# Hi/lo halves of the activations stored in one tile, and the split-precision products of the seven-product FFN path issued as two matmuls instead of three

A Trainium2 kernel in Tile, reviewed for correctness before it was run.

## The reference

~~~python
import math
import jax, jax.numpy as jnp
from jax import lax
import numpy as np
D_MODEL = 1024
BATCH = 1
SEQ = 512
DEPTH = 2
HEAD_DIM = 64
ATTN_Q_HEADS = D_MODEL // (2 * HEAD_DIM)
ATTN_KV_HEADS = max(1, ATTN_Q_HEADS // 4)
RET_HEADS = D_MODEL // (2 * HEAD_DIM)
ATTN_WIDTH = ATTN_Q_HEADS * HEAD_DIM
KV_WIDTH = ATTN_KV_HEADS * HEAD_DIM
RET_WIDTH = RET_HEADS * HEAD_DIM
MIX_WIDTH = ATTN_WIDTH + RET_WIDTH
IN_SPLITS = (ATTN_WIDTH,
             ATTN_WIDTH + KV_WIDTH,
             ATTN_WIDTH + 2 * KV_WIDTH,
             ATTN_WIDTH + 2 * KV_WIDTH + RET_WIDTH,
             ATTN_WIDTH + 2 * KV_WIDTH + 2 * RET_WIDTH,
             ATTN_WIDTH + 2 * KV_WIDTH + 3 * RET_WIDTH)
IN_WIDTH = ATTN_WIDTH + 2 * KV_WIDTH + 4 * RET_WIDTH
WINDOW = 128
ATTN_BLOCK = 128
RET_CHUNK = 128
ROPE_THETA = 10000.0
RET_THETA = 10000.0
D_FF = ((8 * D_MODEL // 3 + 127) // 128) * 128
LN_EPS = 1e-5
GN_EPS = 1e-6
DEEPNORM_ALPHA = (2 * DEPTH) ** 0.25
DEEPNORM_BETA = (8 * DEPTH) ** -0.25
kernel_name = "hybrid_swa_sink_retention_macaron_deepnorm"
def layer_norm(x, g, b):
    xf = x.astype(jnp.float32)
    mu = jnp.mean(xf, axis=-1, keepdims=True)
    var = jnp.mean(jnp.square(xf - mu), axis=-1, keepdims=True)
    return ((xf - mu) * lax.rsqrt(var + LN_EPS)).astype(x.dtype) * g + b
def swiglu_ffn(x, w_gu, w_down):
    a, u = jnp.split(x @ w_gu, 2, axis=-1)
    return (jax.nn.silu(a) * u) @ w_down
def rope_tables(seq):
    pos = jnp.arange(seq, dtype=jnp.float32)
    inv_freq = ROPE_THETA ** (-jnp.arange(0, HEAD_DIM, 2, dtype=jnp.float32) / HEAD_DIM)
    ang = pos[:, None] * inv_freq[None, :]
    return jnp.cos(ang), jnp.sin(ang)
def retention_rotation_tables(seq):
    pos = jnp.arange(seq, dtype=jnp.float32)
    ang_freq = 1.0 / (RET_THETA ** jnp.linspace(0.0, 1.0, HEAD_DIM // 2, dtype=jnp.float32))
    ang = pos[:, None] * ang_freq[None, :]
    return jnp.cos(ang), jnp.sin(ang)
def apply_rope(x, cos, sin):
    c = cos[:, None, :].astype(x.dtype)
    s = sin[:, None, :].astype(x.dtype)
    x1, x2 = jnp.split(x, 2, axis=-1)
    return jnp.concatenate([x1 * c - x2 * s, x2 * c + x1 * s], axis=-1)
def apply_pair_rotation(x, cos, sin):
    c = cos[:, None, :].astype(x.dtype)
    s = sin[:, None, :].astype(x.dtype)
    xe = x[..., 0::2]
    xo = x[..., 1::2]
    return jnp.stack([xe * c - xo * s, xo * c + xe * s], axis=-1).reshape(x.shape)
def sliding_window_sink_attention(q, k, v, sinks):
    B, S, Hq, D = q.shape
    Hkv = k.shape[2]
    G = Hq // Hkv
    C = ATTN_BLOCK
    N = S // C
    qb = (q * (HEAD_DIM ** -0.5)).reshape(B, N, C, Hkv, G, D)
    def with_prev_block(t):
        tb = t.reshape(B, N, C, Hkv, D)
        prev = jnp.pad(tb, ((0, 0), (1, 0), (0, 0), (0, 0), (0, 0)))[:, :-1]
        return jnp.concatenate([prev, tb], axis=2)
    kk = with_prev_block(k)
    vv = with_prev_block(v)
    s = jnp.einsum('bnqhgd,bnkhd->bnhgqk', qb, kk).astype(jnp.float32)
    q_idx = jnp.arange(C)[:, None]
    k_rel = jnp.arange(2 * C)[None, :] - C
    rel = q_idx - k_rel
    band = (rel >= 0) & (rel < WINDOW)
    valid = (jnp.arange(N)[:, None] * C + k_rel) >= 0
    mask = band[None, :, :] & valid[:, None, :]
    s = jnp.where(mask[None, :, None, None, :, :], s, -jnp.inf)
    sink = sinks.astype(jnp.float32).reshape(Hkv, G)[None, None, :, :, None, None]
    m = jnp.maximum(jnp.max(s, axis=-1, keepdims=True), sink)
    p = jnp.exp(s - m)
    denom = jnp.sum(p, axis=-1, keepdims=True) + jnp.exp(sink - m)
    o = jnp.einsum('bnhgqk,bnkhd->bnqhgd', (p / denom).astype(v.dtype), vv)
    return o.reshape(B, S, Hq * D)
def multiscale_retention(q, k, v, gate):
    B, S, H, D = q.shape
    C = RET_CHUNK
    N = S // C
    log_gamma = jnp.log1p(-jnp.exp2(-5.0 - jnp.arange(H, dtype=jnp.float32)))
    idx = jnp.arange(C, dtype=jnp.float32)
    diff = idx[:, None] - idx[None, :]
    decay = jnp.where(diff[None] >= 0,
                      jnp.exp(jnp.maximum(diff, 0.0)[None] * log_gamma[:, None, None]), 0.0)
    w_k = jnp.exp((C - 1.0 - idx)[None, :] * log_gamma[:, None])
    w_q = jnp.exp((idx + 1.0)[None, :] * log_gamma[:, None])
    g_chunk = jnp.exp(C * log_gamma)
    qc = q.reshape(B, N, C, H, D)
    kc = k.reshape(B, N, C, H, D)
    vc = v.reshape(B, N, C, H, D)
    scores = jnp.einsum('bnihd,bnjhd->bnhij', qc, kc) * decay
    intra = jnp.einsum('bnhij,bnjhe->bnihe', scores, vc)
    kv = jnp.einsum('bnjhd,hj,bnjhe->bnhde', kc, w_k, vc)
    def step(state, kv_n):
        return state * g_chunk[None, :, None, None] + kv_n, state
    init = jnp.zeros((B, H, D, D), dtype=kv.dtype)
    _, states = lax.scan(step, init, jnp.moveaxis(kv, 1, 0))
    states = jnp.moveaxis(states, 0, 1)
    cross = jnp.einsum('bnihd,hi,bnhde->bnihe', qc, w_q, states)
    o = (intra + cross).reshape(B, S, H, D).astype(jnp.float32)
    mu = jnp.mean(o, axis=-1, keepdims=True)
    var = jnp.mean(jnp.square(o - mu), axis=-1, keepdims=True)
    o = ((o - mu) * lax.rsqrt(var + GN_EPS)).reshape(B, S, H * D).astype(gate.dtype)
    return jax.nn.silu(gate) * o
def hybrid_mixer(x, w_in, w_out, sinks, rope_cos, rope_sin, ret_cos, ret_sin):
    B, S, _ = x.shape
    h = x @ w_in
    qa, ka, va, qr, kr, vr, gr = jnp.split(h, IN_SPLITS, axis=-1)
    qa = apply_rope(qa.reshape(B, S, ATTN_Q_HEADS, HEAD_DIM), rope_cos, rope_sin)
    ka = apply_rope(ka.reshape(B, S, ATTN_KV_HEADS, HEAD_DIM), rope_cos, rope_sin)
    va = va.reshape(B, S, ATTN_KV_HEADS, HEAD_DIM)
    y_attn = sliding_window_sink_attention(qa, ka, va, sinks)
    qr = apply_pair_rotation(qr.reshape(B, S, RET_HEADS, HEAD_DIM), ret_cos, ret_sin)
    kr = apply_pair_rotation(kr.reshape(B, S, RET_HEADS, HEAD_DIM), ret_cos, ret_sin) * (HEAD_DIM ** -0.5)
    y_ret = multiscale_retention(qr, kr, vr.reshape(B, S, RET_HEADS, HEAD_DIM), gr)
    return jnp.concatenate([y_attn, y_ret], axis=-1) @ w_out
def setup_inputs(seed: int = 0) -> dict:
    key = jax.random.key(seed)
    ks = jax.random.split(key, 16)
    f32 = jnp.float32
    x = jax.random.normal(ks[0], (BATCH, SEQ, D_MODEL), f32)
    col_scale = jnp.concatenate([
        jnp.ones((ATTN_WIDTH + KV_WIDTH,), f32),
        jnp.full((KV_WIDTH,), DEEPNORM_BETA, f32),
        jnp.ones((2 * RET_WIDTH,), f32),
        jnp.full((RET_WIDTH,), DEEPNORM_BETA, f32),
        jnp.ones((RET_WIDTH,), f32)])
    w_in = jax.random.normal(ks[1], (DEPTH, D_MODEL, IN_WIDTH), f32) * (D_MODEL ** -0.5) * col_scale
    w_out = jax.random.normal(ks[2], (DEPTH, MIX_WIDTH, D_MODEL), f32) * (MIX_WIDTH ** -0.5) * DEEPNORM_BETA
    attn_sinks = 0.5 * jax.random.normal(ks[3], (DEPTH, ATTN_Q_HEADS), f32)
    ffn1_w_gu = jax.random.normal(ks[4], (DEPTH, D_MODEL, 2 * D_FF), f32) * (D_MODEL ** -0.5) * DEEPNORM_BETA
    ffn1_w_down = jax.random.normal(ks[5], (DEPTH, D_FF, D_MODEL), f32) * (D_FF ** -0.5) * DEEPNORM_BETA
    ffn2_w_gu = jax.random.normal(ks[6], (DEPTH, D_MODEL, 2 * D_FF), f32) * (D_MODEL ** -0.5) * DEEPNORM_BETA
    ffn2_w_down = jax.random.normal(ks[7], (DEPTH, D_FF, D_MODEL), f32) * (D_FF ** -0.5) * DEEPNORM_BETA
    ln1_g = 1.0 + 0.02 * jax.random.normal(ks[8], (DEPTH, D_MODEL), f32)
    ln1_b = 0.02 * jax.random.normal(ks[9], (DEPTH, D_MODEL), f32)
    ln2_g = 1.0 + 0.02 * jax.random.normal(ks[10], (DEPTH, D_MODEL), f32)
    ln2_b = 0.02 * jax.random.normal(ks[11], (DEPTH, D_MODEL), f32)
    ln3_g = 1.0 + 0.02 * jax.random.normal(ks[12], (DEPTH, D_MODEL), f32)
    ln3_b = 0.02 * jax.random.normal(ks[13], (DEPTH, D_MODEL), f32)
    return {"x": x, "w_in": w_in, "w_out": w_out, "attn_sinks": attn_sinks,
            "ffn1_w_gu": ffn1_w_gu, "ffn1_w_down": ffn1_w_down,
            "ffn2_w_gu": ffn2_w_gu, "ffn2_w_down": ffn2_w_down,
            "ln1_g": ln1_g, "ln1_b": ln1_b, "ln2_g": ln2_g, "ln2_b": ln2_b,
            "ln3_g": ln3_g, "ln3_b": ln3_b}
def reference(x, w_in, w_out, attn_sinks, ffn1_w_gu, ffn1_w_down, ffn2_w_gu, ffn2_w_down,
              ln1_g, ln1_b, ln2_g, ln2_b, ln3_g, ln3_b):
    S = x.shape[1]
    rope_cos, rope_sin = rope_tables(S)
    ret_cos, ret_sin = retention_rotation_tables(S)
    for l in range(DEPTH):
        x = layer_norm(DEEPNORM_ALPHA * x + 0.5 * swiglu_ffn(x, ffn1_w_gu[l], ffn1_w_down[l]),
                       ln1_g[l], ln1_b[l])
        x = layer_norm(DEEPNORM_ALPHA * x + hybrid_mixer(x, w_in[l], w_out[l], attn_sinks[l],
                                                         rope_cos, rope_sin, ret_cos, ret_sin),
                       ln2_g[l], ln2_b[l])
        x = layer_norm(DEEPNORM_ALPHA * x + 0.5 * swiglu_ffn(x, ffn2_w_gu[l], ffn2_w_down[l]),
                       ln3_g[l], ln3_b[l])
    return x
_drawn_inputs = setup_inputs
def setup_inputs(seed=0):
    import zlib
    import numpy as np
    out = dict(_drawn_inputs(seed))
    spreads = {}
    factors = {}
    for name, (base, spread) in spreads.items():
        noise = np.random.default_rng([zlib.crc32(name.encode()), seed]).standard_normal(out[name].shape)
        drawn = base * np.exp(spread * noise) if base else spread * noise
        out[name] = __import__('jax').numpy.asarray(drawn.astype(out[name].dtype))
    for name, factor in factors.items():
        out[name] = (out[name] * factor).astype(out[name].dtype)
    return out
~~~

## The kernel before

This version passed the check below.

~~~python
import math
from contextlib import ExitStack
import concourse.bass as bass
from concourse import mybir
from concourse.masks import make_identity
F32 = mybir.dt.float32
F32R = mybir.dt.float32r
AF = mybir.ActivationFunctionType
ALU = mybir.AluOpType
AX = mybir.AxisListType
PSUM = bass.MemoryType.PSUM
DEPTH = 2
SEQ = 512
D = 1024
DFF = 2816
P = 128
KC = D // P
NFP = DFF // 256
NF = DFF // P
NT = SEQ // P
HD = 64
ALPHA = (2 * DEPTH) ** 0.25
LN_EPS = 1e-5
GN_EPS = 1e-6
SCALE = HD ** -0.5
TAIL = 4
SEVEN = (2, 3, 4, 5, 6, 7, 8, 9, 10)
UBUFS = 6
LOOK = 6
DELAY = (4, 3, 9, 9)
QA, KA, VA, QR, KR, VR, GR = 0, 512, 640, 768, 1280, 1792, 2304
NOSYNC = mybir.DependencyInfo(mybir.DependencyClass.NoSync, mybir.DependencyReason.DATA)
class Weights:
    def __init__(self, T, items):
        self.T, self.items = T, items
        self.emitted = self.taken = self.out = 0
        self.ready = []
        self.raws, self.nraw = {}, 0
    def pump(self):
        while self.emitted < len(self.items) and self.emitted < self.taken + LOOK:
            raw, load, pool, cut = self.items[self.emitted]
            if pool is None and self.out >= UBUFS:
                return
            self.load(raw, load)
            if pool is None:
                self.out += 1
                hi, lo = self.T.units()
            else:
                hi, lo = pool()
            self.ready.append(cut(self.raws[raw], hi, lo))
            self.emitted += 1
            for r2, l2, _, _ in self.items[self.emitted :]:
                if r2 != raw:
                    self.load(r2, l2)
                    break
    def load(self, raw, fn):
        if raw not in self.raws:
            self.raws[raw] = fn()
    def take(self):
        self.out += 1
        return self.T.units()
    def get(self):
        self.pump()
        self.taken += 1
        return self.ready.pop(0)
    def done(self, n=1):
        self.out -= n
        self.pump()
class Trunk:
    def __init__(self, tc, ctx):
        self.tc, self.nc = tc, tc.nc
        self.n = 0
        self.now = 0
        self.pin = True
        self.tasks = []
        self.later = []
        nc = self.nc
        self.base = ctx.enter_context(tc.tile_pool(name="base", bufs=1))
        self.rawp = ctx.enter_context(tc.tile_pool(name="rawp", bufs=2))
        self.unit = ctx.enter_context(tc.tile_pool(name="unit", bufs=UBUFS))
        self.small = ctx.enter_context(tc.tile_pool(name="small", bufs=4))
        self.psum = ctx.enter_context(tc.tile_pool(name="psum", bufs=8, space=PSUM))
        self.ident = self.base.tile([P, P], F32, name="ident")
        make_identity(nc, self.ident)
        self.mhalf = self.base.tile([P, 8], F32, name="mhalf")
        nc.vector.memset(self.mhalf, -0.5)
        self.xh = self.base.tile([P, KC, SEQ], F32R, name="xh")
        self.xl = self.base.tile([P, KC, SEQ], F32R, name="xl")
        self.Y = self.base.tile([P, NT, D], F32, name="Y")
    def spawn(self, gen, delay=0):
        task = [self.now + delay, gen]
        self.tasks.append(task)
        return task
    def run(self, task):
        w = next(task[1], None)
        if w is None:
            self.tasks.remove(task)
            return False
        task[0] = self.now + w
        return True
    def step(self):
        self.now += 1
        for task in list(self.tasks):
            while task in self.tasks and task[0] <= self.now:
                self.run(task)
    def finish(self, tasks):
        for task in tasks:
            while task in self.tasks:
                self.run(task)
    def nm(self, s):
        self.n += 1
        return f"{s}_{self.n}"
    def ps(self):
        return self.psum.tile([P, 512], F32, tag="ps", name=self.nm("ps"))
    def raw(self):
        return self.rawp.tile([P, 2048], F32, tag="raw", name=self.nm("raw"))
    def units(self, pool=None, tag="u", bufs=None):
        pool = pool or self.unit
        kw = {} if bufs is None else {"bufs": bufs}
        hi = pool.tile([P, 1024], F32R, tag=tag + "h", name=self.nm("uh"), **kw)
        lo = pool.tile([P, 1024], F32R, tag=tag + "l", name=self.nm("ul"), **kw)
        return hi, lo
    def split(self, hi, lo, src):
        a = self.nc.scalar.copy(hi, src)
        b = self.nc.vector.tensor_sub(lo, src, hi.bitcast(F32))
        if self.pin:
            self.tc.keep_in_program_order(a)
            self.tc.keep_in_program_order(b)
    def mm3(self, out, a, b, start, stop):
        (ah, al), (bh, bl) = a, b
        mm = self.nc.tensor.matmul
        mm(out, ah, bh, start=start, stop=False)
        mm(out, ah, bl, start=False, stop=False)
        mm(out, al, bh, start=False, stop=stop)
    def chain(self, ins, prev):
        if prev is not None:
            self.tc.add_manual_dep(ins.ins, prev.ins.name, NOSYNC, reason="bank order")
        return ins
    def cols_item(self, w, c0, key):
        def load():
            v = self.raw().rearrange("p (k c) -> p k c", k=KC)
            src = w[:, c0 : c0 + 256].rearrange("(k p) c -> p k c", p=P)
            if self.later is not None:
                self.later.append(lambda: self.nc.sync.dma_start(v[:, :, P:], src[:, :, P:]))
                self.nc.sync.dma_start(v[:, :, :P], src[:, :, :P])
            else:
                self.nc.sync.dma_start(v, src)
            return v
        def cut(c):
            def go(v, hi, lo):
                hv, lv = (t.rearrange("p (k c) -> p k c", k=KC) for t in (hi, lo))
                self.split(hv, lv, v[:, :, c * P : (c + 1) * P])
                return hv, lv
            return go
        return [(key, load, None, cut(c)) for c in range(2)]
    def pair_item(self, w, c0, key):
        load = self.cols_item(w, c0, key)[0][1]
        def cut(c):
            def go(v, hi, lo):
                r = v[:, :, c * P : (c + 1) * P].rearrange("p k (h i e) -> p k h i e", h=2, e=2)
                h5, l5 = (t.rearrange("p (k h e i) -> p k h e i", k=KC, h=2, e=2) for t in (hi, lo))
                for e in range(2):
                    self.split(h5[:, :, :, e, :], l5[:, :, :, e, :], r[:, :, :, :, e])
                return [t.rearrange("p (k c) -> p k c", k=KC) for t in (hi, lo)]
            return go
        return [(key, load, None, cut(c)) for c in range(2)]
    def heads_item(self, w, cp, key):
        def load():
            v = self.raw().rearrange("p (k v e) -> p k v e", k=KC, v=2)
            for kv in range(2):
                c0 = QA + kv * 256 + cp * P
                self.nc.sync.dma_start(v[:, :, kv, :], w[:, c0 : c0 + P].rearrange("(k p) c -> p k c", p=P))
            return v
        def cut(c):
            def go(v, hi, lo):
                h4, l4 = (t.rearrange("p (k v e) -> p k v e", k=KC, v=2) for t in (hi, lo))
                self.split(h4, l4, v[:, :, :, c * HD : (c + 1) * HD])
                return [t.rearrange("p (k c) -> p k c", k=KC) for t in (hi, lo)]
            return go
        return [(key, load, None, cut(c)) for c in range(2)]
    def wide_item(self, w, c0, kh, key):
        def load():
            v = self.raw().rearrange("p (k c) -> p k c", k=4)
            self.nc.sync.dma_start(v, w[kh * 512 : (kh + 1) * 512, c0 : c0 + 512].rearrange("(k p) c -> p k c", p=P))
            return v
        def cut(j):
            def go(v, hi, lo):
                hv, lv = (t.rearrange("p (k c) -> p k c", k=2) for t in (hi, lo))
                self.split(hv, lv, v[:, 2 * j : 2 * j + 2, :])
                return hv, lv
            return go
        return [(key, load, None, cut(j)) for j in range(2)]
    def rows_item(self, w, r0, key, pools, heads=False):
        def load():
            v = self.raw().rearrange("p (c n) -> p c n", c=2)
            if heads:
                for kv in range(2):
                    q0 = kv * 256 + r0 // 2
                    self.nc.sync.dma_start(v[kv * HD : (kv + 1) * HD],
                                           w[q0 : q0 + P, :].rearrange("(c p) n -> p c n", p=HD))
            else:
                self.nc.sync.dma_start(v, w[r0 : r0 + 256, :].rearrange("(c p) n -> p c n", p=P))
            return v
        def cut(c):
            def go(v, hi, lo):
                self.split(hi, lo, v[:, c, :])
                return hi, lo
            return go
        return [(key, load, pools[c], cut(c)) for c in range(2)]
    def seven_items(self, a, u):
        sums = {}
        def blocks(v):
            h = KC // 2
            return v[:, :h, :P], v[:, h:, :P], v[:, :h, P:], v[:, h:, P:]
        def wide(t):
            return t.rearrange("p (k c) -> p k c", k=KC)
        def first(v, hi, lo):
            hv, lv = wide(hi), wide(lo)
            self.split(hv, lv, v[:, :, :P])
            return hv, lv
        def s12(q):
            def go(v, hi, lo):
                s = sums[q] = self.gpool.tile([P, 4, KC // 2, P], F32, tag="S", name=self.nm("S"), bufs=2)
                a11, a12, a21, a22 = blocks(v)
                self.nc.vector.tensor_add(s[:, 0], a21, a22)
                self.nc.vector.tensor_sub(s[:, 1], s[:, 0], a11)
                hv, lv = wide(hi), wide(lo)
                self.split(hv, lv, s[:, 0:2].rearrange("p s k c -> p (s k) c"))
                return hv, lv
            return go
        def s34(q):
            def go(v, hi, lo):
                s = sums[q]
                a11, a12, a21, a22 = blocks(v)
                self.nc.vector.tensor_sub(s[:, 2], a11, a21)
                self.nc.vector.tensor_sub(s[:, 3], a12, s[:, 1])
                hv, lv = wide(hi), wide(lo)
                self.split(hv, lv, s[:, 2:4].rearrange("p s k c -> p (s k) c"))
                return hv, lv
            return go
        def last(v, hi, lo):
            hv, lv = wide(hi), wide(lo)
            for i, r in enumerate((self.W.raws[a[0][0]], v)):
                ks = slice(i * (KC // 2), (i + 1) * (KC // 2))
                self.split(hv[:, ks], lv[:, ks], blocks(r)[3])
            return hv, lv
        (ka, la, _, _), (ku, lu, _, _) = a[0], u[0]
        return [(ka, la, None, first), (ka, la, None, s12(0)), (ka, la, None, s34(0)), (ku, lu, None, last),
                (ku, lu, None, first), (ku, lu, None, s12(1)), (ku, lu, None, s34(1))]
    def ffn_items(self, gu, down, key):
        items = []
        for fp in range(NFP):
            a = self.cols_item(gu, fp * 256, (key, "a", fp))
            u = self.cols_item(gu, DFF + fp * 256, (key, "u", fp))
            if fp == 0:
                items += [a[0], u[0], a[1], u[1]]
            else:
                items += self.seven_items(a, u) if fp in SEVEN else a + u
        for fp in range(NFP):
            late = [self.tail_units if fp * 2 + c >= NF - TAIL else None for c in range(2)]
            items += self.rows_item(down, fp * 256, (key, "d", fp), late)
        return items
    def mix_items(self, w_in, w_out, key):
        items = self.cols_item(w_in, KA, (key, "kv"))
        for cp in range(2):
            items += self.heads_item(w_in, cp, (key, "q", cp))
        for kh in range(2):
            items += self.wide_item(w_in, VR, kh, (key, "vr", kh))
        for pp in range(2):
            k = self.pair_item(w_in, KR + pp * 256, (key, "kr", pp))
            q = self.pair_item(w_in, QR + pp * 256, (key, "qr", pp))
            items += k + q
        for kh in range(2):
            items += self.wide_item(w_in, GR, kh, (key, "gr", kh))
        for j in range(4):
            items += self.rows_item(w_out, j * 256, (key, "o", j), [self.out_units if j < 2 else None] * 2, j < 2)
        return items
    def proj(self, out, u, t0, t1):
        hv, lv = u
        for k in range(KC):
            self.mm3(out, (hv[:, k, :], lv[:, k, :]),
                     (self.xh[:, k, t0:t1], self.xl[:, k, t0:t1]), k == 0, k == KC - 1)
            if k == KC - 1 or (k == KC // 2 - 1 and t1 - t0 == SEQ):
                yield
    def projs(self, *args):
        for _ in self.proj(*args):
            self.step()
    def proj_tok(self, out, us, t):
        ts = slice(t * P, (t + 1) * P)
        for k in range(KC):
            hv, lv = us[k // 2]
            self.mm3(out, (self.xh[:, k, ts], self.xl[:, k, ts]), (hv[:, k % 2, :], lv[:, k % 2, :]),
                     k == 0, k == KC - 1)
            if k % 4 == 3:
                self.step()
    def to_xT(self, src, t, c0, dst=None):
        nc = self.nc
        xh, xl = dst or (self.xh, self.xl)
        b = self.ps()
        for c in range(4):
            nc.tensor.transpose(b[:, c * P : (c + 1) * P], src[:, c * P : (c + 1) * P], self.ident)
        bv = b.rearrange("p (c t) -> p c t", c=4)
        ts = slice(t * P, (t + 1) * P)
        self.split(xh[:, c0 : c0 + 4, ts], xl[:, c0 : c0 + 4, ts], bv)
    def y_to_xT(self, t):
        self.to_xT(self.Y[:, t, :512], t, 0)
        self.to_xT(self.Y[:, t, 512:], t, 4)
        yield 0
    def load_ln(self, pool, g, b, tag="ln"):
        gb = pool.tile([P, 2, D], F32, tag=tag, name=self.nm("ln"))
        self.nc.sync.dma_start(gb[:, 0, :], g.partition_broadcast(P))
        self.nc.sync.dma_start(gb[:, 1, :], b.partition_broadcast(P))
        return gb[:, 0, :], gb[:, 1, :]
    def norm(self, t, halves, gb, out=None, delay=4):
        nc = self.nc
        g, b = gb
        y = self.Y[:, t, :]
        st = self.small.tile([P, 2, 6], F32, tag="st", name=self.nm("st"))
        for h in range(2):
            hs = slice(h * 512, (h + 1) * 512)
            nc.vector.scalar_tensor_tensor(out=y[:, hs], in0=y[:, hs], scalar=ALPHA, in1=halves[h],
                                           op0=ALU.mult, op1=ALU.add)
            nc.vector.bn_stats(out=st[:, h, :], in_=y[:, hs])
        mv = self.small.tile([P, 2], F32, tag="mv", name=self.nm("mv"))
        nc.vector.bn_aggr(out=mv, in_=st)
        ve = self.small.tile([P, 1], F32, tag="ve", name=self.nm("ve"))
        nc.vector.tensor_scalar_add(ve, mv[:, 1:2], LN_EPS)
        rs = self.small.tile([P, 1], F32, tag="rs", name=self.nm("rs"))
        nc.gpsimd.tensor_tensor(out=rs, in0=ve, in1=self.mhalf[:, 0:1], op=ALU.pow)
        nc.vector.scalar_tensor_tensor(out=y, in0=y, scalar=mv[:, 0:1], in1=g, op0=ALU.subtract, op1=ALU.mult)
        parts = [slice(0, D)] if out is None else [slice(0, 512), slice(512, D)]
        for hs in parts:
            nc.vector.scalar_tensor_tensor(out=y[:, hs], in0=y[:, hs], scalar=rs, in1=b[:, hs],
                                           op0=ALU.mult, op1=ALU.add)
            if out is not None:
                nc.sync.dma_start(out[t * P : (t + 1) * P, hs], y[:, hs])
        if out is None:
            self.pend.append(self.spawn(self.y_to_xT(t), delay))
    def tail_units(self):
        return self.units(self.fpool, "tl", TAIL)
    def ffn(self, g, b, out=None):
        nc, tc, W = self.nc, self.tc, self.W
        with ExitStack() as ctx:
            hpool = ctx.enter_context(tc.tile_pool(name=self.nm("ffnh"), bufs=1))
            gctx = ExitStack()
            gp = self.gpool = gctx.enter_context(tc.tile_pool(name=self.nm("ffng"), bufs=1))
            hT = hpool.tile([P, NF, SEQ], F32, name=self.nm("hT"))
            H = KC // 2
            Th = gp.tile([P, 4, H, 256], F32R, name=self.nm("Th"))
            Tl = gp.tile([P, 4, H, 256], F32R, name=self.nm("Tl"))
            def sums_of_x():
                x = hT[:, NF - KC :, :]
                B = [[x[:, i * H : (i + 1) * H, j * 256 : (j + 1) * 256] for j in range(2)] for i in range(2)]
                for i in range(2):
                    ks = slice(i * H, (i + 1) * H)
                    for j in range(2):
                        ts = slice(j * 256, (j + 1) * 256)
                        nc.vector.tensor_add(B[i][j], self.xh[:, ks, ts].bitcast(F32), self.xl[:, ks, ts].bitcast(F32))
                        yield 1
                for i, (dst, p_, q_) in enumerate(((B[0][0], B[0][1], B[0][0]), (B[0][1], B[1][1], B[0][1]),
                                                   (B[1][1], B[1][1], B[0][0]), (B[1][0], B[1][0], B[1][1]))):
                    nc.vector.tensor_sub(dst, p_, q_)
                    self.split(Th[:, i], Tl[:, i], dst)
                    yield 1
            def product(out, u, ui, b):
                for k in range(H):
                    self.mm3(out, (u[0][:, ui * H + k, :], u[1][:, ui * H + k, :]),
                             (b[0][:, k, :], b[1][:, k, :]), k == 0, k == H - 1)
            def xb(i, j):
                return [v[:, i * H : (i + 1) * H, j * 256 : (j + 1) * 256] for v in (self.xh, self.xl)]
            def tb(i):
                return Th[:, i], Tl[:, i]
            T1, T3, T2, T4 = (tb(i) for i in range(4))
            def seven(u0, getu, q, u22):
                w, x, y, z = (self.ps() for _ in range(4))
                lo, hi = slice(0, 256), slice(256, 512)
                C = gp.tile([P, 5, 256], F32, tag="C", name=self.nm("C"), bufs=2)
                p1 = gp.tile([P, 256], F32, tag="p1", name=self.nm("p1"), bufs=2)
                t = gp.tile([P, 512], F32, tag="t2", name=self.nm("t2"), bufs=2)
                two = lambda v: v.rearrange("p (b c) -> p b c", b=2)
                product(w[:, lo], u0, 0, xb(0, 0))
                nc.scalar.copy(p1, w[:, lo])
                product(x[:, hi], u0, 1, xb(1, 0))
                W.done()
                self.step()
                us = getu()
                product(y[:, lo], us, 0, T1)
                product(x[:, lo], us, 1, T2)
                W.done()
                self.step()
                nc.vector.tensor_add(C[:, 0:2], p1[:, None, :].to_broadcast([P, 2, 256]), two(x))
                us = getu()
                product(y[:, hi], us, 0, T3)
                nc.vector.tensor_add(two(t), C[:, 0:1, :].to_broadcast([P, 2, 256]), two(y))
                product(z[:, lo], us, 1, xb(1, 1))
                W.done()
                self.step()
                nc.vector.tensor_add(C[:, 4], t[:, hi], y[:, lo])
                u22 = u22 or getu()
                product(z[:, hi], u22, q, T4)
                self.step()
                nc.vector.tensor_add(C[:, 2:4], two(t), two(z))
                return C[:, 1:5].rearrange("p b c -> p (b c)"), u22
            def glu7(fp):
                a, u22 = seven(W.get(), W.get, 0, None)
                nc.scalar.activation(a, a, AF.Silu)
                u, _ = seven(W.get(), W.get, 1, u22)
                W.done()
                nc.vector.scalar_tensor_tensor(out=hT[:, 2 * fp : 2 * fp + 2, :].rearrange("p f t -> p (f t)"), in0=u,
                                               scalar=0.5, in1=a, op0=ALU.mult, op1=ALU.mult)
            def gate(f, a, u, t0, t1):
                sa = gp.tile([P, 512], F32, tag="t2", name=self.nm("t2"), bufs=2)
                nc.scalar.activation(sa[:, : t1 - t0], a[:, : t1 - t0], AF.Silu)
                nc.vector.scalar_tensor_tensor(out=hT[:, f, t0:t1], in0=u[:, : t1 - t0], scalar=0.5,
                                               in1=sa[:, : t1 - t0], op0=ALU.mult, op1=ALU.mult)
            def glu(au, f, t0, t1):
                a, u = self.ps(), self.ps()
                self.projs(a[:, : t1 - t0], au[0], t0, t1)
                self.projs(u[:, : t1 - t0], au[1], t0, t1)
                gate(f, a, u, t0, t1)
            for fp in range(NFP):
                if fp == 0:
                    us = [W.get() for _ in range(6)]
                    self.pin = False
                    au = [us[0:2], us[2:4]]
                    self.finish(self.pend[:2])
                    more = []
                    for t0 in (0, 256):
                        for c in range(2):
                            glu(au[c], c, t0, t0 + 256)
                            if t0:
                                W.done(2)
                        self.finish(self.pend[2:])
                        if not t0:
                            xs = self.spawn(sums_of_x(), 1)
                        self.pend = []
                        more.append(self.ps())
                        self.projs(more[-1][:, :256], us[4], t0, t0 + 256)
                    W.done()
                    continue
                if fp == 1:
                    a1, u0 = us[5], W.get()
                    for i in range(2):
                        t0 = i * 256
                        u = self.ps()
                        self.projs(u[:, :256], u0, t0, t0 + 256)
                        gate(2, more[i], u, t0, t0 + 256)
                    W.done()
                    u1 = W.get()
                    glu((a1, u1), 3, 0, SEQ)
                    W.done(2)
                    continue
                if fp == NFP - 1:
                    early = W.take()
                    hv = [v.rearrange("p (f t) -> p f t", f=2) for v in early]
                    self.split(hv[0], hv[1], hT[:, 0:2, :])
                if fp in SEVEN:
                    self.finish([xs])
                    glu7(fp)
                    continue
                a0, a1, u0 = W.get(), W.get(), W.get()
                glu((a0, u0), fp * 2, 0, SEQ)
                W.done(2)
                u1 = W.get()
                glu((a1, u1), fp * 2 + 1, 0, SEQ)
                W.done(2)
            gctx.close()
            pool = self.fpool = ctx.enter_context(tc.tile_pool(name=self.nm("ffnd"), bufs=1))
            acc = [[self.ps() for _ in range(2)] for _ in range(NT)]
            def halves():
                for f in range(2):
                    yield hv[0][:, f, :], hv[1][:, f, :]
                for f in range(2, NF):
                    hh = pool.tile([P, 512], F32R, tag="hh", name=self.nm("hh"), bufs=TAIL)
                    hl = pool.tile([P, 512], F32R, tag="hl", name=self.nm("hl"), bufs=TAIL)
                    self.split(hh, hl, hT[:, f, :])
                    yield hh, hl
            def down(f, u, h, t, q):
                ts = slice(t * P, (t + 1) * P)
                hs = slice(q * 512, (q + 1) * 512)
                self.mm3(acc[t][q], (h[0][:, ts], h[1][:, ts]), (u[0][:, hs], u[1][:, hs]), f == 0, f == NF - 1)
            split = halves()
            ahead = [next(split), next(split)]
            for f in range(NF - TAIL):
                if f == NF // 3:
                    gb = self.load_ln(pool, g, b)
                u, h = W.get(), ahead.pop(0)
                ahead.append(next(split))
                for t in range(NT):
                    for q in range(2):
                        down(f, u, h, t, q)
                    if t % 2:
                        self.step()
                W.done(2 if f == 1 else 1)
            ahead += list(split)
            us = [W.get() for _ in range(TAIL)]
            self.pend = []
            for t in range(NT):
                for q in range(2):
                    for i in range(TAIL):
                        down(NF - TAIL + i, us[i], ahead[i], t, q)
                    self.step()
                self.norm(t, acc[t], gb, out, DELAY[t])
    def big(self, shape, dt=F32):
        return self.mpool.tile(shape, dt, tag="t4k", name=self.nm("b"), bufs=8)
    def out_units(self):
        return self.big([P, 1024], F32R), self.big([P, 1024], F32R)
    def tmp(self, tag, bufs, dt=F32):
        return self.cpool.tile([P, 512], dt, tag=tag, name=self.nm(tag), bufs=bufs)
    def mixer(self, sinks, cst, g, b):
        nc, tc, W = self.nc, self.tc, self.W
        with ExitStack() as ctx:
            cp = self.cpool = ctx.enter_context(tc.tile_pool(name=self.nm("mixc"), bufs=1))
            pool = self.mpool = ctx.enter_context(tc.tile_pool(name=self.nm("mix"), bufs=1))
            self.c = {}
            c = self.c
            def const(name, tag=None):
                ap = cst[name]
                c[name] = cp.tile(list(ap.shape), F32, tag=tag or name, name=self.nm(name))
                nc.sync.dma_start(c[name], ap)
            const("ropeC", "cos")
            const("ropeS", "sin")
            for name in ("band", "causal", "diag", "rsc"):
                const(name)
            sk = c["sk"] = cp.tile([P, 8], F32, name=self.nm("sk"))
            nc.sync.dma_start(sk, sinks.partition_broadcast(P))
            c["nsk"] = cp.tile([P, 8], F32, name=self.nm("nsk"))
            nc.vector.tensor_scalar_mul(c["nsk"], sk, -1.0)
            self.kT = [self.tmp("qk", 6, F32R) for _ in range(2)]
            vaT = self.tmp("rr", 7)
            va = self.va = [cp.tile([P, 2, NT, P], F32R, name=self.nm("va")) for _ in range(2)]
            self.qT = [[self.big([P, 2, SEQ], F32R) for _ in range(2)] for _ in range(2)]
            for v in va:
                for kv in range(2):
                    nc.gpsimd.memset(v[:, kv, :, (1 - kv) * HD : (2 - kv) * HD].bitcast(F32), 0.0)
            self.O = pool.tile([P, NT, 512], F32, name=self.nm("O"))
            yah = pool.tile([P, 4, SEQ], F32R, name=self.nm("yah"))
            yal = pool.tile([P, 4, SEQ], F32R, name=self.nm("yal"))
            self.ya = (yah, yal)
            vr = self.vr = pool.tile([P, NT, 512], F32, tag="vr", name=self.nm("vr"))
            def emit_T(kind, u, t0, t1):
                n = t1 - t0
                b_ = self.ps()
                self.projs(b_[:, :n], u, t0, t1)
                C, S = c["ropeC"][:, t0:t1], c["ropeS"][:, t0:t1]
                if kind == "v":
                    nc.scalar.copy(vaT[:, t0:t1], b_[:, :n])
                    return
                r_ = self.tmp("rr", 7)
                self.rotate(r_[:, :n], b_, C, S, n)
                if kind == "k":
                    hi, lo = (x[:, t0:t1] for x in self.kT)
                else:
                    hi, lo = (x[:, kind % 2, t0:t1] for x in self.qT[kind // 2])
                self.split(hi, lo, r_[:, :n])
            first = [(kind, W.get()) for kind in ("k", "v", 0, 1, 2)]
            self.finish(self.pend[:2])
            for kind, u in first:
                if kind in (1, 2):
                    self.finish([self.pend[1 + kind]])
                emit_T(kind, u, 0, 256)
            self.pend = []
            for kind, u in first:
                emit_T(kind, u, 256, SEQ)
                W.done()
            emit_T(3, W.get(), 0, SEQ)
            W.done()
            const("retC", "cos")
            const("retS", "sin")
            b_ = self.ps()
            for n in range(NT):
                nc.tensor.transpose(b_[:, n * P : (n + 1) * P], vaT[:, n * P : (n + 1) * P], self.ident)
            for kv in range(2):
                cs = slice(kv * HD, (kv + 1) * HD)
                self.split(va[0][:, kv, :, cs], va[1][:, kv, :, cs], b_.rearrange("p (n c) -> p n c", n=NT)[:, :, cs])
            att, ret = [], []
            us = [W.get() for _ in range(4)]
            for t in range(NT):
                acc = self.ps()
                self.proj_tok(acc, us, t)
                if t == 0:
                    for n in range(NT):
                        rec = {}
                        for kv in range(2):
                            att.append(self.spawn(self.attention(n, kv, rec), 2 * (2 * n + kv)))
                nc.scalar.copy(vr[:, t, :], acc)
            W.done(4)
            for pp in range(2):
                kq = [[None, None], [None, None]]
                for i in range(2):
                    for cc in range(2):
                        b_ = self.ps()
                        self.projs(b_, W.get(), 0, SEQ)
                        W.done()
                        dst = self.tmp("qk", 6)
                        self.rotate(dst, b_, c["retC"], c["retS"], SEQ)
                        kq[cc][i] = dst
                        if i:
                            ret.append(self.spawn(self.retention(pp * 2 + cc, kq[cc][1], kq[cc][0]), 2))
            us = [W.get() for _ in range(4)]
            gates = []
            for t in range(NT):
                acc = self.ps()
                self.proj_tok(acc, us, t)
                sg = self.tmp("rr", 7)
                nc.scalar.activation(sg, acc, AF.Silu)
                gates.append(sg)
                if t == 2:
                    self.finish(att)
                    self.finish(ret)
                    gb = self.load_ln(pool, g, b, "vr")
            W.done(4)
            def gated(t):
                nc.vector.tensor_mul(gates[t], gates[t], self.O[:, t, :])
                yield 0
                self.to_xT(gates[t], t, 0)
            gd = [self.spawn(gated(0), 0)]
            self.finish(gd)
            gd = [None] + [self.spawn(gated(t), 4 * (t - 1) + 1) for t in range(1, NT)]
            wo = [W.get() for _ in range(8)]
            self.pend = []
            for t in range(NT):
                acc = [self.ps() for _ in range(2)]
                ts = slice(t * P, (t + 1) * P)
                for j in range(8):
                    if j == 4 and t:
                        self.finish([gd[t]])
                    yh, yl = self.ya if j < 4 else (self.xh, self.xl)
                    cc = j % 4
                    for h in range(2):
                        hs = slice(h * 512, (h + 1) * 512)
                        self.mm3(acc[h], (yh[:, cc, ts], yl[:, cc, ts]), (wo[j][0][:, hs], wo[j][1][:, hs]),
                                 j == 0, j == 7)
                    if j % 2:
                        self.step()
                self.norm(t, acc, gb)
            W.done(4)
    def rotate(self, dst, src, C, S, n):
        nc = self.nc
        sw = self.tmp("sw", 2)
        for q in range(4):
            o = q ^ 1
            nc.scalar.copy(sw[q * 32 : q * 32 + 32, :n], src[o * 32 : o * 32 + 32, :n])
        nc.vector.tensor_mul(dst, src[:, :n], C)
        nc.gpsimd.tensor_mul(sw[:, :n], sw[:, :n], S)
        nc.vector.tensor_add(dst, dst, sw[:, :n])
    def attention(self, n, kv, rec):
        nc = self.nc
        c = self.c
        k0 = max(n - 1, 0) * P
        nk = (n + 1) * P - k0
        nb = nk // P
        ns = slice(n * P, (n + 1) * P)
        pr = slice(kv * HD, (kv + 1) * HD)
        hs = slice(kv * 4, kv * 4 + 4)
        den = self.small.tile([P, 4], F32, tag="den", name=self.nm("den"))
        s = self.big([P, 4, 2 * P])
        for c2 in range(2):
            sb = self.ps().rearrange("p (c k) -> p c k", c=2)
            q, k = self.qT[c2], self.kT
            for cc in range(2):
                self.mm3(sb[:, cc, :nk], (q[0][pr, cc, ns], q[1][pr, cc, ns]),
                         (k[0][pr, k0 : k0 + nk], k[1][pr, k0 : k0 + nk]), True, True)
            nc.vector.tensor_tensor(out=s[:, c2 * 2 : c2 * 2 + 2, :nk], in0=sb[:, :, :nk],
                                    in1=c["band"][:, None, 2 * P - nk :].to_broadcast([P, 2, nk]), op=ALU.min)
        m = self.small.tile([P, 4], F32, tag="m", name=self.nm("m"))
        nc.vector.tensor_reduce(out=m, in_=s[:, :, :nk], op=ALU.max, axis=AX.X)
        nc.vector.scalar_tensor_tensor(out=m, in0=m, scalar=-SCALE, in1=c["nsk"][:, hs], op0=ALU.mult, op1=ALU.min)
        es = self.small.tile([P, 4], F32, tag="es", name=self.nm("es"))
        nc.vector.tensor_add(es, m, c["sk"][:, hs])
        for cc in range(4):
            nc.scalar.activation(s[:, cc, :nk], s[:, cc, :nk], AF.Exp, bias=m[:, cc : cc + 1], scale=SCALE,
                                 accum_out=den[:, cc : cc + 1])
        nc.scalar.activation(es, es, AF.Exp)
        nc.vector.tensor_add(den, den, es)
        nc.vector.reciprocal(den, den)
        for cc in range(4):
            nc.scalar.activation(s[:, cc, :nk], s[:, cc, :nk], AF.Copy, scale=den[:, cc : cc + 1])
        yield 4
        pT = [self.big([P, 2, 512], F32R) for _ in range(2)]
        for kb in range(nb):
            tb = self.ps()
            for cc in range(4):
                nc.tensor.transpose(tb[:, cc * P : (cc + 1) * P], s[:, cc, kb * P : (kb + 1) * P], self.ident)
            self.split(pT[0][:, kb, :], pT[1][:, kb, :], tb)
        yield 1
        if kv == 0:
            rec["yb"] = self.ps()
        yb = rec["yb"]
        for kb in range(nb):
            blk = n - nb + 1 + kb
            self.mm3(yb, (self.va[0][:, kv, blk, :], self.va[1][:, kv, blk, :]), (pT[0][:, kb, :], pT[1][:, kb, :]),
                     kv == 0 and kb == 0, kv == 1 and kb == nb - 1)
        if kv == 1:
            self.split(self.ya[0][:, :, ns], self.ya[1][:, :, ns], yb.rearrange("p (c q) -> p c q", c=4))
    def retention(self, p, qT, kT):
        nc = self.nc
        c, vr, O = self.c, self.vr, self.O
        cj, wk, wq, g128 = (c["rsc"][:, i, :] for i in range(4))
        hp = slice(2 * p, 2 * p + 2)
        ST = []
        banks = [self.ps() for _ in range(2)]
        for n in range(NT):
            ns = slice(n * P, (n + 1) * P)
            for h, sb in enumerate(banks):
                pr = slice(h * HD, (h + 1) * HD)
                nc.tensor.matmul(sb[:, ns], kT[pr, ns], qT[pr, ns], start=True, stop=True)
        for h, sb in enumerate(banks):
            st = self.tmp("rr", 7).rearrange("p (n i) -> p n i", n=NT)
            nc.vector.scalar_tensor_tensor(out=st, in0=sb.rearrange("p (n i) -> p n i", n=NT),
                                           scalar=cj[:, 2 * p + h : 2 * p + h + 1],
                                           in1=c["causal"][:, None, :].to_broadcast([P, NT, P]),
                                           op0=ALU.mult, op1=ALU.mult)
            ST.append(st)
        kb = self.ps()
        for n in range(NT - 1):
            ns = slice(n * P, (n + 1) * P)
            nc.tensor.transpose(kb[:, ns], kT[:, ns], self.ident)
        N3 = (NT - 1) * P
        kw = self.tmp("rr", 7)[:, :N3]
        nc.vector.tensor_tensor(out=kw.rearrange("p (n h e) -> p n h e", n=NT - 1, h=2),
                                in0=kb[:, :N3].rearrange("p (n h e) -> p n h e", n=NT - 1, h=2),
                                in1=wk[:, None, hp, None].to_broadcast([P, NT - 1, 2, HD]), op=ALU.mult)
        yield 1
        kvb = self.ps()
        for n in range(NT - 1):
            ns = slice(n * P, (n + 1) * P)
            nc.tensor.matmul(kvb[:, ns], kw[:, ns], vr[:, n, p * P : (p + 1) * P], start=True, stop=True)
        st = self.tmp("rr", 7)[:, :N3].rearrange("p (n e) -> p n e", n=NT - 1)
        nc.vector.tensor_tensor(out=st, in0=kvb[:, :N3].rearrange("p (n e) -> p n e", n=NT - 1),
                                in1=c["diag"][:, None, :].to_broadcast([P, NT - 1, P]), op=ALU.mult)
        for n in range(1, NT - 1):
            nc.vector.scalar_tensor_tensor(out=st[:, n, :], in0=st[:, n - 1, :], scalar=g128[:, p : p + 1],
                                           in1=st[:, n, :], op0=ALU.mult, op1=ALU.add)
        yield 1
        ob = self.ps()
        prev = None
        for n in range(NT):
            ns = slice(n * P, (n + 1) * P)
            if n:
                ins = nc.tensor.matmul(ob[:, ns], qT[:, ns], st[:, n - 1, :], start=True, stop=False)
                prev = self.chain(ins, prev)
            for h in range(2):
                o0 = n * P + h * HD
                ins = nc.tensor.matmul(ob[:, o0 : o0 + HD], ST[h][:, n, :],
                                       vr[:, n, p * P + h * HD : p * P + (h + 1) * HD],
                                       start=n == 0, stop=n == 0 or h == 1)
                prev = self.chain(ins, prev)
        G = 2 * NT
        oc = self.tmp("rr", 7).rearrange("p (n h e) -> p n h e", n=NT, h=2)
        nc.vector.tensor_tensor(out=oc, in0=ob.rearrange("p (n h e) -> p n h e", n=NT, h=2),
                                in1=wq[:, None, hp, None].to_broadcast([P, NT, 2, HD]), op=ALU.mult)
        ocg = oc.rearrange("p n h e -> p (n h) e")
        mu = self.small.tile([P, G], F32, tag="gmu", name=self.nm("gmu"))
        nc.vector.tensor_reduce(out=mu, in_=ocg, op=ALU.add, axis=AX.X)
        nc.vector.tensor_scalar_mul(mu, mu, 1.0 / HD)
        nc.vector.tensor_tensor(out=ocg, in0=ocg, in1=mu[:, :, None].to_broadcast([P, G, HD]), op=ALU.subtract)
        sq = self.tmp("rr", 7).rearrange("p (g e) -> p g e", g=G)
        nc.scalar.activation(sq, ocg, AF.Square)
        yield 1
        var = self.small.tile([P, G], F32, tag="gvar", name=self.nm("gvar"))
        nc.vector.tensor_reduce(out=var, in_=sq, op=ALU.add, axis=AX.X)
        nc.vector.tensor_scalar(out=var, in0=var, scalar1=1.0 / HD, scalar2=GN_EPS, op0=ALU.mult, op1=ALU.add)
        nc.gpsimd.tensor_tensor(out=var, in0=var, in1=self.mhalf[:, :G], op=ALU.pow)
        nc.vector.tensor_tensor(out=O[:, :, p * P : (p + 1) * P].rearrange("p n (h e) -> p n h e", h=2), in0=oc,
                                in1=var.rearrange("p (n h) -> p n h", n=NT)[:, :, :, None].to_broadcast([P, NT, 2, HD]),
                                op=ALU.mult)
def build(tc, x, w_in, w_out, sinks, f1gu, f1d, f2gu, f2d, l1g, l1b, l2g, l2b, l3g, l3b, cst, out):
    with ExitStack() as ctx:
        T = Trunk(tc, ctx)
        nc = tc.nc
        def load_x(t):
            nc.sync.dma_start(T.Y[:, t, :], x[0, t * P : (t + 1) * P, :])
        load_x(0)
        load_x(1)
        T.pend = [T.spawn(T.y_to_xT(t), DELAY[3]) for t in range(NT)]
        T.finish(T.pend[:2])
        items = []
        for l in range(DEPTH):
            items += T.ffn_items(f1gu[l], f1d[l], (l, 0))
            items += T.mix_items(w_in[l], w_out[l], (l, 1))
            items += T.ffn_items(f2gu[l], f2d[l], (l, 2))
        T.W = Weights(T, items)
        for i in (0, 1):
            T.W.load(items[i][0], items[i][1])
        for fn in T.later:
            fn()
        T.later = None
        load_x(2)
        load_x(3)
        for l in range(DEPTH):
            T.ffn(l1g[l], l1b[l])
            T.mixer(sinks[l], cst, l2g[l], l2b[l])
            T.ffn(l3g[l], l3b[l], out[0] if l == DEPTH - 1 else None)
def tables():
    import numpy as np
    f = np.float32
    pos = np.arange(SEQ, dtype=f)
    rope_f = f(10000.0) ** (-np.arange(0, HD, 2, dtype=f) / f(HD))
    ret_f = f(1.0) / (f(10000.0) ** np.linspace(0.0, 1.0, HD // 2, dtype=f))
    t = {}
    for nm, fr in (("rope", rope_f), ("ret", ret_f)):
        ang = (pos[:, None] * fr[None, :]).astype(f)
        c, s = np.cos(ang).T, np.sin(ang).T
        t[nm + "C"] = np.concatenate([c, c, c, c], 0)
        t[nm + "S"] = np.concatenate([-s, s, -s, s], 0)
    i, j = np.arange(P)[:, None], np.arange(P)[None, :]
    big = np.finfo(f).max
    t["band"] = np.concatenate([np.where(j > i, big, -big), np.where(j <= i, big, -big)], 1)
    t["causal"] = (j >= i).astype(f)
    t["diag"] = ((i // HD) == (j // HD)).astype(f)
    lg = np.log1p(-np.exp2(-5.0 - np.arange(8, dtype=np.float64)))
    a = np.arange(P, dtype=np.float64)[:, None]
    r = np.zeros((P, 4, 8))
    r[:, 0] = np.exp(-(a + 1.0) * lg) * SCALE
    r[:, 1] = np.exp((P - 1.0 - a) * lg) * SCALE
    r[:, 2] = np.exp((a + 1.0) * lg)
    g = np.exp(P * lg)
    for p in range(4):
        r[:HD, 3, p], r[HD:, 3, p] = g[2 * p], g[2 * p + 1]
    t["rsc"] = r
    return {n: np.ascontiguousarray(v, dtype=f) for n, v in t.items()}
_INS = ['x', 'w_in', 'w_out', 'attn_sinks', 'ffn1_w_gu', 'ffn1_w_down', 'ffn2_w_gu', 'ffn2_w_down',
        'ln1_g', 'ln1_b', 'ln2_g', 'ln2_b', 'ln3_g', 'ln3_b']
_OUTS = [((1, SEQ, D), 'float32')]
def kernel(**inputs):
    import numpy as _np
    import concourse.bacc as _bacc
    import concourse.tile as _tile
    from concourse import mybir as _mybir
    from concourse.bass_utils import run_bass_kernel_spmd as _run
    nc = _bacc.Bacc("TRN2", target_bir_lowering=False, num_devices=1, dynamic_dma_scratch_size=1024)
    arrays, args, cst = {}, [], {}
    for name in _INS:
        a = _np.ascontiguousarray(inputs[name])
        arrays[f"in_{name}_dram"] = a
        args.append(nc.dram_tensor(f"in_{name}_dram", a.shape, _mybir.dt.from_np(a.dtype), kind="ExternalInput").ap())
    for name, a in tables().items():
        arrays[f"c_{name}_dram"] = a
        cst[name] = nc.dram_tensor(f"c_{name}_dram", a.shape, _mybir.dt.from_np(a.dtype), kind="ExternalInput").ap()
    out = nc.dram_tensor("out_0_dram", _OUTS[0][0], F32, kind="ExternalOutput").ap()
    with _tile.TileContext(nc) as tc:
        build(tc, *args, cst, out)
    r = _run(nc, [arrays], core_ids=[0])
    return r.results[0]["out_0_dram"]
~~~

## The change

The seven-product path multiplies split float32r operands with three matmuls per K-chunk: high×high, high×low and low×high. The change puts the high and low halves of the moving operand into one tile (`x2`, `T2`), so a single access pattern covers both. One 512-column matmul against `ah` then streams `bh` and `bl`, and its output pattern visits the same 256 PSUM columns twice so that both products accumulate there. This drops one matmul instruction and one pass over the same stationary operand per chunk.

~~~diff
--- before.py
+++ after.py
@@ -83,10 +83,10 @@
         self.ident = self.base.tile([P, P], F32, name="ident")
         make_identity(nc, self.ident)
         self.mhalf = self.base.tile([P, 8], F32, name="mhalf")
         nc.vector.memset(self.mhalf, -0.5)
-        self.xh = self.base.tile([P, KC, SEQ], F32R, name="xh")
-        self.xl = self.base.tile([P, KC, SEQ], F32R, name="xl")
+        self.x2 = self.base.tile([P, 2, KC, SEQ], F32R, name="x2")
+        self.xh, self.xl = self.x2[:, 0], self.x2[:, 1]
         self.Y = self.base.tile([P, NT, D], F32, name="Y")
     def spawn(self, gen, delay=0):
         task = [self.now + delay, gen]
         self.tasks.append(task)
@@ -125,8 +125,14 @@
         b = self.nc.vector.tensor_sub(lo, src, hi.bitcast(F32))
         if self.pin:
             self.tc.keep_in_program_order(a)
             self.tc.keep_in_program_order(b)
+    def mm2(self, out, a, b2, start, stop):
+        ah, al = a
+        mm = self.nc.tensor.matmul
+        n = out.shape[-1]
+        mm(out, al, b2[:, 0, :], start=start, stop=False)
+        mm(out[:, None, :].to_broadcast([P, 2, n]), ah, b2, start=False, stop=stop)
     def mm3(self, out, a, b, start, stop):
         (ah, al), (bh, bl) = a, b
         mm = self.nc.tensor.matmul
         mm(out, ah, bh, start=start, stop=False)
@@ -345,10 +351,10 @@
             gctx = ExitStack()
             gp = self.gpool = gctx.enter_context(tc.tile_pool(name=self.nm("ffng"), bufs=1))
             hT = hpool.tile([P, NF, SEQ], F32, name=self.nm("hT"))
             H = KC // 2
-            Th = gp.tile([P, 4, H, 256], F32R, name=self.nm("Th"))
-            Tl = gp.tile([P, 4, H, 256], F32R, name=self.nm("Tl"))
+            T2 = gp.tile([P, 2, 4, H, 256], F32R, name=self.nm("T2"))
+            Th, Tl = T2[:, 0], T2[:, 1]
             def sums_of_x():
                 x = hT[:, NF - KC :, :]
                 B = [[x[:, i * H : (i + 1) * H, j * 256 : (j + 1) * 256] for j in range(2)] for i in range(2)]
                 for i in range(2):
@@ -363,14 +369,14 @@
                     self.split(Th[:, i], Tl[:, i], dst)
                     yield 1
             def product(out, u, ui, b):
                 for k in range(H):
-                    self.mm3(out, (u[0][:, ui * H + k, :], u[1][:, ui * H + k, :]),
-                             (b[0][:, k, :], b[1][:, k, :]), k == 0, k == H - 1)
+                    self.mm2(out, (u[0][:, ui * H + k, :], u[1][:, ui * H + k, :]),
+                             b[:, :, k, :], k == 0, k == H - 1)
             def xb(i, j):
-                return [v[:, i * H : (i + 1) * H, j * 256 : (j + 1) * 256] for v in (self.xh, self.xl)]
+                return self.x2[:, :, i * H : (i + 1) * H, j * 256 : (j + 1) * 256]
             def tb(i):
-                return Th[:, i], Tl[:, i]
+                return T2[:, :, i]
             T1, T3, T2, T4 = (tb(i) for i in range(4))
             def seven(u0, getu, q, u22):
                 w, x, y, z = (self.ps() for _ in range(4))
                 lo, hi = slice(0, 256), slice(256, 512)
~~~

## The check

The check is the build for the chip, then a run in the instruction-level simulator with its race detector on. The run must end, and the outputs must be finite and agree with the reference within bounds. The ways it can end:

A. it passes
B. a data race: two accesses to the same memory (SBUF, PSUM or DRAM) that nothing orders, a PSUM bank conflict among them
C. a semaphore race: a wait that different increments can meet, or an increment or clear that is not ordered with a wait and can change what the wait sees
D. deadlock or hang: instructions wait on each other for ever, whether the build finds the cycle, the simulator stops, or the run times out
E. NaN or inf turns up in an output or on the way
F. wrong values: finite, but they differ from the reference by more than the check allows
G. a read of memory that was never written or still holds another tile's data, or an access out of bounds
H. the build refuses the kernel: no space, an operand or instruction that the hardware rules do not allow, or a check of the builder such as low-precision accumulation
I. the chip stops the program with an error

## The review, before the run

**Output pattern of `mm2` (least trusted).** `mm(out[:, None, :].to_broadcast([P, 2, n]), ah, b2, start=False, stop=stop)` names each of 256 PSUM columns twice, with step 0 on the middle dimension. The result is right only if the second visit adds to what the first visit left. If the old sum is read once for the whole instruction and stored back, the last visit wins. `ah*bh` is then lost in every chunk and only the two small correction terms remain, which is grossly wrong and finite.

The Trainium skill's "PSUM — Partial Sum Buffer" describes a write without `first_mm` as deciding element by element: add where the bit is set, overwrite where it is clear. Under that rule column j first receives `ah*bh` and, 256 columns later, `ah*bl`. No line of the kernel exercised a repeated output before, so this rests on how faithfully the simulator follows that rule.

**Written bits.** The plain matmul `mm(out, al, b2[:, 0, :], start=start, stop=False)` comes first. At k = 0 it clears the bank's bits and sets those of the 256 columns. The repeated matmul always has `start=False`, so it finds its bits set on both visits. With `start=True` on the repeated matmul, the second visit could have overwritten the first; the order avoids this.

**Two groups in one bank.** `x[:, hi]` is complete before `x[:, lo]` starts, and the same holds for the halves of `y` and `z`. A later start clears bits and keeps data. `w[:, lo]` is alone in its bank. This is as in the passing version.

**Shapes and limits.**
- `xb` returns `[P, 2, 4, 256]` and `tb(i)` returns `T2[:, :, i]` of the same shape. `b[:, :, k, :]` is therefore `[P, 2, 256]`, matching the output pattern.
- The moving size is 2×256 = 512, exactly the limit.
- The touched output is 256 float32 columns, at bytes 0–1023 or 1024–2047 of one bank. A bank check that counted 512 elements from column 256 instead of using steps would refuse it; one that uses steps accepts it.
- The high-to-low step is 8×512 = 4096 elements in `x2` and 4×4×256 = 4096 in `T2`, which fits a 16-bit step. Dimension 0 is still the partition.
- `[:, None, ...]` on an already sliced access pattern is used elsewhere (`wk[:, None, hp, None]`), though only for inputs.

**Storage.** `x2` is 2×8×512×4 = 32 KiB per partition, equal to the old `xh` plus `xl`. `T2` is 32 KiB, equal to `Th` plus `Tl`. No pool grows.

**Other users of the halves.** `self.xh, self.xl = self.x2[:, 0], self.x2[:, 1]` are `[P, KC, SEQ]` views. `proj`, `proj_tok`, `to_xT` and `sums_of_x` index them with the same three subscripts. `split` still writes `hi` on ScalarE, then `lo` on VectorE from `hi.bitcast(F32)`.

**Ordering.** Merging the tiles can only add edges between accesses to the two halves, all in program order. `glu7` runs after `self.finish([xs])`, so all four `T2` blocks are emitted before the first product reads them. The next writers of `x2` come from `norm` tasks, after all the products that read it. Tile tracks the reads of both halves through the pattern of `b2`. The step-0 output covers the same interval as the plain output, so the copies and adds that read `w`, `x`, `y` and `z` still wait for it.

**Slots and counts.** `W.get`, `W.done` and the four `self.ps()` tiles per `seven` call are unchanged.

**Uninitialised reads.** Every `[P, 2, 256]` slice has both halves written by `split` first.

**Numerics.** The same three terms are summed in another order (low×high first), with a difference at float32 rounding level.

Everything but the repeated output is closed by lines of code. That one is supported by the documented per-element accumulate, with lost additions or a builder refusal as the alternatives.

Chances: A 0.47, B 0.02, C 0.01, D 0.02, E 0.01, F 0.32, G 0.02, H 0.12, I 0.01.

Forecast: A

## The result

The version was refused by the build.

~~~text
AssertionError: Matmult output 0 (ps_71_616): the access pattern [[512, 128], [0, 2], [1, 256]] ([step, count] pairs, steps in elements) names some elements more than once. No semaphore wait can go between two writes of one instruction, and bass does not define which of them stays (an accumulating DMA loses additions). Name each element once, or split the instruction into several, each waiting for the one before to complete.
  line 411, in glu7: a, u22 = seven(W.get(), W.get, 0, None)
  line 387, in seven: product(w[:, lo], u0, 0, xb(0, 0))
  line 373, in product: self.mm2(out, (u[0][:, ui * H + k, :], u[1][:, ui * H + k, :]),
  line 134, in mm2: mm(out[:, None, :].to_broadcast([P, 2, n]), ah, b2, start=False, stop=stop)
~~~

## Why

**The fault.** The refused line is the second matmul of `mm2`:

`mm(out[:, None, :].to_broadcast([P, 2, n]), ah, b2, start=False, stop=stop)`

`out` is a 256-column slice of a `[P, 512]` PSUM tile. `out[:, None, :]` inserts a dimension of size 1, and `to_broadcast([P, 2, n])` stretches it to 2 with step 0. The output pattern becomes what the message prints: `[[512, 128], [0, 2], [1, 256]]`.

In each partition that pattern names 2 × 256 = 512 elements, but only 256 of them are distinct. Column j is named at position j and again at position 256 + j. The builder refuses an instruction whose output "names some elements more than once".

**How the message comes about.** The trace runs from `a, u22 = seven(W.get(), W.get, 0, None)` through `product(w[:, lo], u0, 0, xb(0, 0))` into `mm2`. Trips `fp == 0` and `fp == 1` end in `continue` without calling `seven`, and `SEVEN` begins at 2. So the first `mm2` call of the program comes at `fp == 2` of the first FFN, in the `a` half, with k = 0.

There the plain matmul `mm(out, al, b2[:, 0, :], start=start, stop=False)` is accepted. The next line raises. The stop comes at the instruction call, so nothing was simulated and no value or race was examined. Every `mm2` call has this output form, so the other products would meet the same check.

The written bits do not enter into it. Issuing the low×high matmul first, so that both visits would find the bits set, does not change the output pattern.

**Repair.** No repair is shown. The smallest one keeps the merged tiles and issues the two products as separate matmuls in `mm2` (not run):

- `mm(out, ah, b2[:, 0, :], start=False, stop=False)`
- `mm(out, ah, b2[:, 1, :], start=False, stop=stop)`

Each instruction then names each of the 256 columns once, and accumulation happens between matmuls, as in `mm3` of the version that passed. This removes the repeated write rather than hiding it from the check. `b2[:, 0, :]` was already accepted as a moving operand by the plain matmul, and `b2[:, 1, :]` has the same shape.

The cost is the aim of the change: three matmuls per chunk again. Sending the two products to disjoint columns and adding them afterwards would also give a pattern without repeats, but it needs twice the PSUM columns and an extra add. That is a larger rewrite, also not run.

**Lines with nothing to do with it.** The message concerns output 0 only. The tiles `self.x2` and `T2`, the views `self.xh, self.xl` and `Th, Tl`, and the functions `xb` and `tb` hold, fill or address the moving operand of the products, not their output. The tile allocations and views were traced as far as the first product without complaint.

**Not settled.** No run shows whether the rest of the version would pass once this line is changed. No run shows either what a repeated output would have accumulated, in the simulator or on a chip. On that point the message says that bass does not define which of the two writes stays.

## On a chip

Nothing shown settles whether a chip would sum both visits: the Trainium skill's "PSUM — Partial Sum Buffer" says a matmul without `first_mm` adds element by element where the bit is set, but it reports no measurement of one matmul that visits an element twice. The refusal rests on the builder's rule that such an output is undefined, so harm on a chip is neither shown nor excluded.

## The review in hindsight

The review put its least trust in the right line and wrote out the repeated naming, but it chose A at 0.47 and gave H only 0.12. The step that went wrong is "No line of the kernel exercised a repeated output before, so this rests on how faithfully the simulator follows that rule." That sentence takes it that the instruction reaches the simulator, and its paragraph asks only what the second visit would add.

Where a builder check on the output was spelled out, it was a different one: "A bank check that counted 512 elements from column 256 instead of using steps would refuse it". The review's close does list a builder refusal as an alternative for the repeated output, but no step examines whether an output may name an element twice at all.

The code gave the warning before any run. The pattern names 2 × 256 elements over 256 columns, and every other `to_broadcast` in the kernel is on an input (`in1`, or the second argument of `tensor_add`); the review noted "though only for inputs" of the inserted dimension and drew nothing from it. The Trainium skill's "DMA: Bandwidth & Descriptors" warns of the same form in a DMA destination, a step of 0 with a count above 1, where an accumulating DMA loses additions. That is not a rule for matmuls, but it was reason to ask whether the builder guards repeated outputs.

The points on storage, the shape of `b2` and the step between halves were not contradicted as far as the build went.

## What to carry to other kernels

When a change puts a broadcast or a step of 0 on an instruction's output, compare the elements named with the distinct elements. If the first number is larger, the builder can refuse the instruction whatever the accumulation hardware would do. Repeats belong on inputs; accumulate into one place with separate instructions, ordered one after another, as the three-matmul form that passed does. When an access form appears for the first time in a kernel, ask whether the builder accepts it before working out what value it would give.
